# A change to a kernel

A Trainium2 kernel in Tile for eight cores. Each change is traced through the code before it is run; then its result is given, and at the end why.

## The inputs

From the reference program:

~~~python
D_MODEL = 1024
BATCH = 1
SEQ = 128
DEPTH = 1
DEC_BATCH = 1
DEC_SEQ = 2048
PAST_LEN = 128
GRID_W = 64
EPS = 1e-6
A_WIDTH = D_MODEL // 2
A_HEADS = 4
A_DV = A_WIDTH // A_HEADS
A_KWIDTH = A_WIDTH // 2
A_DK = A_KWIDTH // A_HEADS
A_RANK = 16
A_TAU = 16.0
A_CHUNK = 64
B_WIDTH = D_MODEL // 4
B_KSIZE = 31
C_WIDTH = D_MODEL // 4
C_HEADS = 4
C_HEAD_DIM = C_WIDTH // C_HEADS
C_CHUNK = 128
MIX_WIDTH = A_WIDTH + B_WIDTH + C_WIDTH
D_FF = 4 * D_MODEL
N_MOD = 6
IN_SPLITS = (
    A_KWIDTH,
    2 * A_KWIDTH,
    2 * A_KWIDTH + A_WIDTH,
    2 * A_KWIDTH + 2 * A_WIDTH,
    2 * A_KWIDTH + 2 * A_WIDTH + 2 * A_RANK,
    2 * A_KWIDTH + 2 * A_WIDTH + 2 * A_RANK + 2 * B_WIDTH,
)
IN_WIDTH = 2 * A_KWIDTH + 2 * A_WIDTH + 2 * A_RANK + 2 * B_WIDTH + 2 * C_WIDTH
kernel_name = "hybrid_gla_conformer_gmlp_diffusion_step"
_drawn_inputs = setup_float32
def setup_float32(seed: int = 0) -> dict:
    key = jax.random.key(0)
    ks = jax.random.split(key, 32)
    f32 = jnp.float32
    L = DEPTH
    def nrm(k, shape, scale):
        return jax.random.normal(k, shape, f32) * scale
    return {
        "x_prompt": nrm(ks[0], (BATCH, SEQ, D_MODEL), 1.0),
        "x_sample": nrm(ks[1], (DEC_BATCH, DEC_SEQ, D_MODEL), 1.0),
        "c": nrm(ks[2], (DEC_BATCH, D_MODEL), 1.0),
        "state_gla": nrm(ks[3], (DEC_BATCH, DEPTH, 2, A_HEADS, A_DK, A_DV), 1.0),
        "c_ctx": nrm(ks[4], (D_MODEL,), 1.0),
        "w_mod": nrm(ks[5], (L, D_MODEL, N_MOD * D_MODEL), 0.5 * D_MODEL ** -0.5),
        "b_mod": nrm(ks[6], (L, N_MOD * D_MODEL), 0.05),
        "norm1_g": 1.0 + nrm(ks[7], (L, D_MODEL), 0.05),
        "w_in": nrm(ks[8], (L, D_MODEL, IN_WIDTH), D_MODEL ** -0.5),
        "w_a_gate": nrm(ks[9], (L, 2, A_RANK, A_KWIDTH), A_RANK ** -0.5),
        "b_a_gate": nrm(ks[10], (L, 2, A_KWIDTH), 0.5),
        "a_norm_g": 1.0 + nrm(ks[11], (L, A_DV), 0.05),
        "w_dw": nrm(ks[12], (L, B_KSIZE, 1, B_WIDTH), B_KSIZE ** -0.5),
        "b_ln_g": 1.0 + nrm(ks[13], (L, B_WIDTH), 0.05),
        "b_ln_b": nrm(ks[14], (L, B_WIDTH), 0.05),
        "c_ln_g": 1.0 + nrm(ks[15], (L, C_WIDTH), 0.05),
        "c_ln_b": nrm(ks[16], (L, C_WIDTH), 0.05),
        "w_s": nrm(ks[17], (L, C_HEADS, C_CHUNK, C_CHUNK), C_CHUNK ** -0.5),
        "b_s": 1.0 + nrm(ks[18], (L, C_HEADS, C_CHUNK), 0.1),
        "w_out": nrm(ks[19], (L, MIX_WIDTH, D_MODEL), MIX_WIDTH ** -0.5),
        "norm2_g": 1.0 + nrm(ks[20], (L, D_MODEL), 0.05),
        "w_ff1": nrm(ks[21], (L, D_MODEL, D_FF), D_MODEL ** -0.5),
        "w_ff2": nrm(ks[22], (L, D_FF, D_MODEL), D_FF ** -0.5),
        "final_g": 1.0 + nrm(ks[23], (D_MODEL,), 0.05),
    }
def setup_float32(seed=0):
    import zlib
    import numpy as np
    out = dict(_drawn_inputs(seed))
    spreads = {}
    factors = {'state_gla': 8.0,
     'a_norm_g': 6.779,
     'b_ln_g': 8.0,
     'b_ln_b': 8.0,
     'c_ln_g': 8.0,
     'c_ln_b': 8.0,
     'b_s': 5.139,
     'norm2_g': 4.658}
    for name, (base, spread) in spreads.items():
        noise = np.random.default_rng([zlib.crc32(name.encode()), seed]).standard_normal(out[name].shape)
        drawn = base * np.exp(spread * noise) if base else spread * noise
        out[name] = __import__('jax').numpy.asarray(drawn.astype(out[name].dtype))
    for name, factor in factors.items():
        out[name] = (out[name] * factor).astype(out[name].dtype)
    return out
def setup_inputs():
    return {k: jnp.asarray(v).astype(jnp.bfloat16) for k, v in setup_float32(0).items()}
~~~

## The kernel

This version passes the check below. Parts that the changes do not touch are left out, as marked.

~~~python
import concourse.bass as bass
from concourse import mybir
BF = mybir.dt.bfloat16
F32 = mybir.dt.float32
AF = mybir.ActivationFunctionType
ALU = mybir.AluOpType
EPS = 1e-6
ALL = [list(range(8))]
def input_shard_spec():
    return {"x_sample": (None, ("core_a", "core_b", "hbm"), None)}
def kernel(tc, ins, outs):
    nc = tc.nc
    PE, ACT, DVE, POOL, SP = nc.tensor, nc.scalar, nc.vector, nc.gpsimd, nc.sync
    pid = nc.partition_id()
    y_prompt, y_sample, new_state = outs
    W_IN, W_OUT, W_F1 = 0, 41984, 41984 + 16384
    SYNC = mybir.DependencyInfo(mybir.DependencyClass.Sync, mybir.DependencyReason.DATA)
    def after(later, earlier, why):
        tc.add_manual_dep(later.ins, earlier.ins.name, SYNC, reason=why)
    with (
        tc.tile_pool(name="wp", bufs=1) as wp,
        tc.tile_pool(name="keep", bufs=1) as kp,
        tc.psum_pool(name="ps", bufs=8) as pp,
    ):
        def ps(shape, dtype=F32, name="ps"):
            return pp.tile(shape, dtype, name=name, tag="ps")
        def kt(shape, dtype, name):
            return kp.tile(shape, dtype, name=name, tag=name)
        mixer = tc.tile_pool(name="mixer", bufs=1)
        mp = mixer.__enter__()
        def mt(shape, dtype, name, bufs=None, tag=None):
            tag = tag or name
            return mp.tile(shape, dtype, name=name, tag=tag) if bufs is None else mp.tile(
                shape, dtype, name=name, tag=tag, bufs=bufs)
        def rstd(out, in_):
            ACT.activation(out=out, in_=in_, func=AF.Ln, bias=epsc[0:out.shape[0], :])
            ACT.activation(out=out, in_=out, func=AF.Exp, scale=-0.5)
# ... lines 38 to 42 left out
        DEPTH = 2
        gate = []
        def load(out, in_):
            d = SP.dma_start(out=out, in_=in_)
            if len(stream) >= DEPTH:
                after(d, stream[-DEPTH], "at most two weight loads in flight")
            elif gate:
                after(d, gate[0], "weights behind the first exchange")
            stream.append(d)
        xs = [mt([128, 1024], BF, f"x{i}") for i in range(3)]
        xo = mt([16, 1024], BF, "xo")
        vst = mt([96, 128], BF, "vst")
        wm1 = mt([128, 8, 256], BF, "wm1")
        wm2 = wp.tile([128, 8, 512], BF, name="wm2", offset=W_F1 + 16384)
        wmod = ins["w_mod"][0].rearrange("(k p) n -> p k n", p=128)
# ... lines 58 to 66 left out
        assert off == 93
        def vload(eng, key):
            src = ins[key]
            full = src[:] if len(src.shape) == 1 else src[:].flatten()
            n = 1
            for s in src.shape:
                n *= s
            eng.dma_start(out=vst[voff[key]:voff[key] + n // 128, :], in_=full.rearrange("(r p) -> r p", p=128))
# ... lines 75 to 79 left out
        SP.dma_start(out=wm1[:], in_=wmod[:, :, bass.ds(pid * 256, 256)])
        SP.dma_start(out=xs[0][:], in_=xsrc[0, 0:128, :])
        SP.dma_start(out=xs[1][:], in_=xsrc[0, 128:256, :])
        SP.dma_start(out=xs[2][:], in_=ins["x_prompt"][0])
        SP.dma_start(out=xo[:], in_=ins["x_prompt"][0, bass.ds(pid * 16, 16), :])
        for key in vkeys[2:]:
            vload(SP, key)
        ident = kt([128, 128], BF, "ident")
        POOL.memset(ident[:], 1.0)
        POOL.affine_select(out=ident[:], in_=ident[:], compare_op=ALU.is_equal, fill=0.0, base=0,
                           pattern=[[-1, 128]], channel_multiplier=1)
        def vec(key, i=0, n=1):
            return vT[:, voff[key] + i:voff[key] + i + n]
        vT = kt([128, 96], F32, "vT")
        warm = ps([128, 128])
        def keep_warm(n):
            for _ in range(n):
                PE.matmul(warm[:], ident[:], ident[:], start=True, stop=True)
# ... lines 98 to 104 left out
        DVE.tensor_single_scalar(out=chalf[:], in_=cps[:], scalar=0.5, op=ALU.mult)
        scT = mt([128, 2, 8], BF, "scT")
        DVE.scalar_tensor_tensor(out=scT[:].rearrange("p a b -> p (a b)"), in0=cth[:], scalar=1.0, in1=chalf[:],
                                 op0=ALU.add, op1=ALU.mult)
        def modpart(wm, n, name):
            mps = ps([2, n])
            for k in range(8):
                PE.matmul(mps[:], scT[:, :, k], wm[:, k, :], start=(k == 0), stop=(k == 7))
            mine = mt([2, n], BF, "mine" + name)
            gate.append(DVE.tensor_copy(out=mine[:], in_=mps[:]))
            every = mt([2, 8, n], BF, "every1", tag="evs") if name == "1" else wp.tile(
                [2, 8, n], BF, name="every2", offset=W_F1 + 16384 + 8192)
            with tc.collective(replica_groups=ALL, shared_outs=[every[:]], sems=1) as cc:
                (recv,) = cc.sems
                inc = cc.remote_dma_broadcast_einops(every[:], mine[:], remote_sem=recv, repeat="R p f -> S p R f")
                cc.wait_inc(recv, inc, acquire=[every[:]])
            return every
        def modT(every, n, base, name):
            nch = 8 * n // 128
            tps = ps([128, nch, 2])
            ev = every[:].rearrange("p r (h c) -> p (r h) c", c=128)
            for i in range(nch):
                PE.matmul(tps[:, i, :], ev[:, i, :], ident[0:2, 0:2], start=True, stop=True)
            t = kt([128, 2, nch], F32, "mod" + name)
            for w in range(2):
                DVE.tensor_tensor(out=t[:, w, :], in0=tps[:, :, w], in1=vec("b_mod", base, nch), op=ALU.add)
            return t
        ev1 = modpart(wm1, 256, "1")
        win = ins["w_in"][0].rearrange("(k p) n -> p k n", p=128)
        groups = {"lrglu": (1536, 2080), "k": (256, 512), "v": (512, 1024), "q": (0, 256),
                  "g": (1024, 1536), "uv": (2080, 2592)}
        wi = {}
        o = W_IN
        for g, (a, b) in groups.items():
            kk = 8 if b - a == 256 else 4
            wi[g] = []
            for h in range(8 // kk):
                t = wp.tile([128, kk, b - a], BF, name=f"wi_{g}{h}", offset=o)
                o += kk * (b - a) * 2
                wi[g].append(t)
        def load_win(g):
            a, b = groups[g]
            for h, t in enumerate(wi[g]):
                kk = t.shape[1]
                load(t[:], win[:, h * kk:(h + 1) * kk, a:b])
        def W(g, k, a, b):
            kk = wi[g][0].shape[1]
            return wi[g][k // kk][:, k % kk, a:b]
        load_win("lrglu")
        load_win("k")
        wg = mt([33, 512], BF, "wg")
        POOL.memset(wg[:], 0.0)
        SP.dma_start(out=wg[0:16, 0:256], in_=ins["w_a_gate"][0, 0])
        SP.dma_start(out=wg[16:32, 256:512], in_=ins["w_a_gate"][0, 1])
        SP.dma_start(out=wg[32:33, :], in_=ins["b_a_gate"][:].flatten().rearrange("(o n) -> o n", o=1))
        wdr = mt([8, 8, 4, 32], BF, "wdr")
        POOL.memset(wdr[:], 0.0)
        wds = ins["w_dw"][0].rearrange("t o (g c) -> t (o g) c", c=32)
        for t in range(4):
            n = 8 if t < 3 else 7
            SP.dma_start(out=wdr[0:n, :, t, :], in_=wds[t::4])
        load_win("v")
        for h in range(2):
            load(wm2[:, 4 * h:4 * h + 4, :], wmod[:, 4 * h:4 * h + 4, bass.ds(2048 + pid * 512, 512)])
        load_win("q")
        wsr = mt([128, 4, 128], BF, "wsr")
        SP.dma_start(out=wsr[:], in_=ins["w_s"][0].rearrange("h p q -> p h q"))
        bsb = mt([128, 2, 128], BF, "bsb")
        for g in range(2):
            SP.dma_start(out=bsb[g * 64:(g + 1) * 64], in_=ins["b_s"][0].rearrange("(ct g) p -> g ct p", g=2)[g]
                         .partition_broadcast(64))
        load_win("g")
        lng = mt([128, 256], BF, "lng")
        lnb = mt([128, 256], BF, "lnb")
        SP.dma_start(out=lng[:], in_=ins["c_ln_g"][0].partition_broadcast(128))
        SP.dma_start(out=lnb[:], in_=ins["c_ln_b"][0].partition_broadcast(128))
        s0 = mt([128, 4, 128], BF, "s0")
        sg = ins["state_gla"][0, 0].rearrange("z (hp g) d v -> z hp g d v", g=2)
        for z in range(2):
            for hp in range(2):
                SP.dma_start(out=s0[:, z * 2 + hp, :], in_=sg[z, hp].rearrange("g d v -> (g d) v"))
        load_win("uv")
        wo = []
        for q in range(4):
            t = wp.tile([128, 2, 1024], BF, name=f"wo{q}", offset=W_OUT + q * 4096)
            load(t[:], ins["w_out"][0].rearrange("(k p) n -> p k n", p=128)[:, 2 * q:2 * q + 2, :])
            wo.append(t)
        f1 = []
        f1s = ins["w_ff1"][0].rearrange("(k p) n -> p k n", p=128)
        def load_f1(j):
            base = W_F1 + j * 16384 if j < 3 else W_IN
            for q in range(4):
                t = wp.tile([128, 8, 256], BF, name=f"f1_{j}{q}", offset=base + q * 4096)
                c0 = j * 1024 + q * 256
                load(t[:], f1s[:, :, c0:c0 + 256])
                f1.append(t)
# ... lines 201 to 203 left out
        POOL.affine_select(out=msk[:, 0, :], in_=msk[:, 0, :], compare_op=ALU.is_ge, fill=0.0, base=0,
                           pattern=[[1, 128]], channel_multiplier=-1)
        POOL.affine_select(out=msk[:, 1, :], in_=msk[:, 1, :], compare_op=ALU.is_ge, fill=0.0, base=0,
                           pattern=[[-1, 128]], channel_multiplier=1)
        half = mt([128, 2], BF, "half")
        POOL.memset(half[:], 1.0 / 16)
        POOL.affine_select(out=half[:, 0:1], in_=half[:, 0:1], compare_op=ALU.is_ge, fill=0.0, base=63,
                           pattern=[[0, 1]], channel_multiplier=-1)
        POOL.affine_select(out=half[:, 1:2], in_=half[:, 1:2], compare_op=ALU.is_ge, fill=0.0, base=-64,
                           pattern=[[0, 1]], channel_multiplier=1)
        half32 = mt([128, 2], F32, "half32")
        DVE.tensor_copy(out=half32[:], in_=half[:])
# ... lines 216 to 226 left out
        DVE.tensor_tensor(out=cen_d[:], in0=ident[:], in1=cen_o[:], op=ALU.add)
        ones_d = kt([128, 128], BF, "ones_d")
# ... lines 229 to 234 left out
        DVE.tensor_copy(out=mcore[:], in_=cmpt[:, :, bass.ds(7 - pid, 8)])
        msko = mt([128, 2, 16], BF, "msko")
        DVE.tensor_copy(out=msko[:], in_=msk[:, :, bass.ds(pid * 16, 16)])
        vps = ps([128, 96], BF)
        PE.transpose(vps[:, 0:93], vst[0:93, :], ident[0:93, 0:93])
        DVE.tensor_copy(out=vT[:, 0:93], in_=vps[:, 0:93])
# ... lines 241 to 251 left out
        xh = mt([128, 8, 384], BF, "xh")
# ... lines 253 to 264 left out
        for k in range(8):
# ... lines 266 to 270 left out
            else:
                ACT.activation(out=hT[:, k, 272:400], in_=xh[:, k, 256:384], func=AF.Identity,
                               scale=A1[:, 1, k:k + 1], bias=m1[:, 1, k:k + 1])
        DVE.tensor_copy(out=hT[:, :, 0:16], in_=hT[:, :, bass.ds(272 + pid * 16, 16)])
        def zT(grp, c0, n=128, a=16, b=400):
            p = ps([n, b - a])
            for k in range(8):
                PE.matmul(p[:], W(grp, k, c0, c0 + n), hT[:, k, a:b], start=(k == 0), stop=(k == 7))
            return p
        mod32 = mt([128, 32], BF, "mod32")
        DVE.tensor_tensor(out=mod32[:], in0=ident[:, 0:32], in1=ident[:, 32:64], op=ALU.add)
        for g in range(2, 4):
            DVE.tensor_tensor(out=mod32[:], in0=mod32[:], in1=ident[:, 32 * g:32 * g + 32], op=ALU.add)
        cwp = ps([128, 8, 8])
        for g in range(8):
            PE.matmul(cwp[:, g, :], wdr[:, g].rearrange("q t c -> q (t c)"), ident[0:8, 0:8], start=True, stop=True)
        cw = mt([128, 8, 8], BF, "cw")
        DVE.tensor_single_scalar(out=cw[:], in_=cwp[:], scalar=0.5, op=ALU.mult)
        dgw = wp.tile([128, 8, 8, 32], BF, name="dgw", offset=W_F1 + 2 * 16384)
        for g in range(8):
            POOL.tensor_tensor(out=dgw[:, g], in0=mod32[:].unsqueeze(1).to_broadcast([128, 8, 32]),
                               in1=cw[:, g].unsqueeze(2).to_broadcast([128, 8, 32]), op=ALU.mult)
        xcpad = mt([128, 2, 476], BF, "xcpad")
        POOL.memset(xcpad[:], 0.0)
        xcp = mt([128, 2, 158], BF, "xcp")
        POOL.memset(xcp[:], 0.0)
        ths = []
        for ct in range(2):
            pb = zT("lrglu", 32 + 256 + ct * 128)
            th = mt([128, 384], BF, "th", bufs=2)
            ACT.activation(out=th[:], in_=pb[:], func=AF.Tanh, scale=0.5)
            ths.append(th)
        lrT = mt([33, 384], BF, "lrT")
        POOL.memset(lrT[32:33, :], 1.0)
        p = zT("lrglu", 0, 32)
        ACT.copy(out=lrT[0:32, :], in_=p[:])
        for ct in range(2):
            th = ths[ct]
            pa = zT("lrglu", 32 + ct * 128)
            rowsv = xcpad[:, ct, 0:470].rearrange("p (r s) -> p r s", s=94)[:, 0:4, 15:79]
            DVE.scalar_tensor_tensor(out=rowsv, in0=th[:, 0:256].rearrange("p (r s) -> p r s", s=64), scalar=1.0,
                                     in1=pa[:, 0:256].rearrange("p (r s) -> p r s", s=64), op0=ALU.add, op1=ALU.mult)
            DVE.scalar_tensor_tensor(out=xcp[:, ct, 15:143], in0=th[:, 256:384], scalar=1.0, in1=pa[:, 256:384],
                                     op0=ALU.add, op1=ALU.mult)
            DVE.tensor_copy(out=xcpad[:, ct, 376:422], in_=xcp[:, ct, bass.ds(pid * 16, 46)])
        xim = wp.tile([128, 8, 472], BF, name="xim", offset=W_F1 + 2 * 16384 + 4096)
        xcd = nc.dram_tensor("xcd", (8, 32, 476), BF)
        SP.dma_start(out=xcd[:].rearrange("(a g) c l -> (g c) a l", a=2), in_=xcpad[:])
        for t in range(4):
            SP.dma_start(out=xim[t * 32:(t + 1) * 32], in_=xcd[:, :, t:t + 472].rearrange("g c l -> c g l"))
        nc.scalar.preload_act_table_set("natural_log_exp_and_others")
        la = []
        for c in range(3):
            lp = ps([128, 512])
            PE.matmul(lp[:], lrT[:, c * 128:(c + 1) * 128], wg[:], start=True, stop=True)
            lx = mt([128, 512], F32, "lx", bufs=2)
            ACT.activation(out=lx[:], in_=lp[:], func=AF.Abs)
            ACT.activation(out=lx[:], in_=lx[:], func=AF.Exp, scale=-1.0)
            ACT.activation(out=lx[:], in_=lx[:], func=AF.Ln, bias=1.0)
# ... lines 330 to 337 left out
        for c in range(3):
# ... lines 339 to 342 left out
            t = mt([128, 512], BF, f"vN{c}")
            DVE.tensor_copy(out=t[:], in_=p[:])
            vN.append(t)
        xT = kt([128, 8, 272], BF, "xT")
        for k in range(8):
            tp = ps([128, 272], BF)
            PE.transpose(tp[:, 0:16], xo[:, k * 128:(k + 1) * 128], ident[0:16, 0:16])
            for i in range(2):
                PE.transpose(tp[:, 16 + i * 128:16 + (i + 1) * 128], xs[i][:, k * 128:(k + 1) * 128], ident[:])
            DVE.tensor_copy(out=xT[:, k, :], in_=tp[:])
        et = mt([128, 3, 4, 2], F32, "et")
        tot = ps([128, 3, 4, 2])
        bps = []
        for c in range(3):
            bp = ps([128, 4, 128])
            for zh in range(4):
                PE.matmul(bp[:, zh, :], la[c][:, zh * 128:(zh + 1) * 128], tri[:, zh // 2, :], start=True, stop=True)
            for zh in range(4):
                PE.matmul(tot[:, c, zh, :], la[c][:, zh * 128:(zh + 1) * 128], half[:], start=True, stop=True)
# ... lines 362 to 380 left out
        D = mt([128, 2, 4], F32, "D")
# ... lines 382 to 384 left out
        for hp in range(2):
            p = zT("q", hp * 128, 128, 0, 272)
            ACT.mul(out=qT[:, hp, :], in_=p[:], mul=0.125)
        def sums(c):
            ke = mt([128, 4, 128], BF, "ke", bufs=2)
            for zh in range(4):
                DVE.tensor_scalar(out=ke[:, zh, :], in0=kd[c][:, zh, :], scalar1=es[:, c, zh:zh + 1], scalar2=None,
                                  op0=ALU.mult)
            kp_ = ps([128, 4, 128], BF)
            for zh in range(4):
                PE.transpose(kp_[:, zh, :], ke[:, zh, :], ident[:])
            kn = mt([128, 4, 128], BF, "kn", bufs=2)
            (DVE.tensor_copy if c % 2 else ACT.copy)(out=kn[:], in_=kp_[:])
            kv = ps([128, 4, 128])
            for zh in range(4):
                for g in range(2):
                    h = 2 * (zh % 2) + g
                    PE.matmul(kv[g * 64:g * 64 + 64, zh, :], kn[:, zh, g * 64:g * 64 + 64],
                              vN[c][:, h * 128:(h + 1) * 128], start=True, stop=True)
            return kv
        msg = mt([128, 4, 129], BF, "msg")
        A0s = mt([128, 4, 128], F32, "A0s", tag="x0")
        kv0, kv1 = sums(0), sums(1)
        kvs = (kv0, kv1)
        for z in range(2):
            near, far = z, 1 - z
            ACT.copy(out=A0s[:, 2 * z:2 * z + 2, :], in_=kvs[near][:, 2 * z:2 * z + 2, :])
            for zh in range(2 * z, 2 * z + 2):
                DVE.scalar_tensor_tensor(out=msg[:, zh, 0:128], in0=A0s[:, zh, :], scalar=et[:, far, zh, 1 - z:2 - z],
                                         in1=kvs[far][:, zh, :], op0=ALU.mult, op1=ALU.add)
        DVE.tensor_tensor(out=msg[:, :, 128], in0=D[:, 0, :], in1=D[:, 1, :], op=ALU.mult)
# ... lines 416 to 418 left out
            inc = cc.remote_dma_broadcast_einops(evs[:], msg[:].rearrange("p a b -> p (a b)"), remote_sem=recv,
                                                 repeat="R p f -> S p R f")
            cc.wait_inc(recv, inc, acquire=[evs[:]])
        ev2 = modpart(wm2, 512, "2")
        kv2 = sums(2)
        Ap = mt([128, 4, 128], BF, "Ap", tag="x1")
        ACT.copy(out=Ap[:], in_=kv2[:])
        ns = new_state[0, 0].rearrange("z (hp g) d v -> z hp g d v", g=2)
        qd = []
        for c in range(3):
            ep = mt([128, 4, 128], BF, "ep", bufs=2)
            ACT.activation(out=ep[:], in_=bps[c][:], func=AF.Exp)
            n = 16 if c == 2 else 128
            q0 = 0 if c == 2 else 16 + c * 128
            tq = mt([128, 4, n], BF, f"qd{c}")
            for z in range(2):
                e = ep[:, 2 * z:2 * z + 2, bass.ds(pid * 16, 16)] if c == 2 else ep[:, 2 * z:2 * z + 2, :]
                DVE.tensor_tensor(out=tq[:, 2 * z:2 * z + 2, :], in0=e, in1=qT[:, :, q0:q0 + n], op=ALU.mult)
            qd.append(tq)
        for z in range(2):
            for hp in range(2):
                SP.dma_start(out=ns[z, hp].rearrange("g d v -> (g d) v"), in_=Ap[:, z * 2 + hp, :])
        nc.scalar.preload_act_table_set("gelu_apprx_tanh_and_others")
        mixT = kt([128, 8, 272], BF, "mixT")
        ybf = mt([128, 2, 272], BF, "ybf")
        def conv(ct):
            yp = ps([128, 5, 64])
            for q in range(8):
                for g in range(4):
                    xr = xim[:, 4 * ct + g, 0:470].rearrange("p (r s) -> p r s", s=94)[:, :, 4 * q:4 * q + 64]
                    PE.matmul(yp[32 * g:32 * g + 32], dgw[:, 4 * ct + g, q, :], xr, start=(q == 0), stop=(q == 7))
            ypf = yp[:].rearrange("p a b -> p (a b)")
            ACT.copy(out=ybf[:, ct, 16:272], in_=ypf[:, 0:256])
            ACT.copy(out=ybf[:, ct, 0:16], in_=ypf[:, 256:272])
        han = mt([128, 1], F32, "han")
        DVE.tensor_single_scalar(out=han[:], in_=vec("a_norm_g"), scalar=0.5, op=ALU.mult)
        G = mt([128, 4, 272], BF, "G")
        for h in range(4):
            p = zT("g", h * 128, 128, 0, 272)
            th = mt([128, 272], BF, "th", bufs=2)
            ACT.activation(out=th[:], in_=p[:], func=AF.Tanh, scale=0.5)
            gt = mt([128, 272], BF, "gt", bufs=2)
            DVE.scalar_tensor_tensor(out=gt[:], in0=th[:], scalar=1.0, in1=p[:], op0=ALU.add, op1=ALU.mult)
            DVE.tensor_scalar(out=G[:, h, :], in0=gt[:], scalar1=han[:], scalar2=None, op0=ALU.mult)
        am = [[None, None] for _ in range(3)]
        for c in range(3):
            n = 16 if c == 2 else 128
            m = msko if c == 2 else msk
            for g in range(2):
                sl = slice(g * 64, g * 64 + 64)
# ... lines 469 to 477 left out
        tp = ps([128, 4, 128], BF)
        for h in range(4):
            PE.transpose(tp[:, h, :], wsr[:, h, :], ident[:])
        DVE.tensor_copy(out=wsT[:], in_=tp[:])
        wso = mt([128, 4, 16], BF, "wso")
        DVE.tensor_copy(out=wso[:], in_=wsT[:, :, bass.ds(pid * 16, 16)])
        bso = mt([128, 2, 16], BF, "bso")
        DVE.tensor_copy(out=bso[:], in_=bsb[:, :, bass.ds(pid * 16, 16)])
        uT = mt([128, 2, 272], BF, "uT")
        vga = mt([128, 3, 256], F32, "vga", tag="xh")
        vgs = [vga[:, c, :] for c in range(3)]
        mv = mt([128, 3, 2], F32, "mv")
        for c in range(3):
            p = ps([128, 256])
            for k in range(8):
                PE.matmul(p[:], hT[:, k, 16 + c * 128:16 + (c + 1) * 128], W("uv", k, 256, 512), start=(k == 0),
                          stop=(k == 7))
            vg = vgs[c]
# ... lines 496 to 499 left out
        rv = mt([128, 3], F32, "rv")
        DVE.tensor_single_scalar(out=rv[:], in_=mv[:, :, 1], scalar=EPS, op=ALU.add)
        POOL.tensor_tensor(out=rv[:], in0=rv[:], in1=mhalf[:].to_broadcast([128, 3]), op=ALU.pow)
        for ct in range(2):
            p = zT("uv", ct * 128, 128, 0, 272)
            ACT.activation(out=uT[:, ct, :], in_=p[:], func=AF.Gelu_apprx_tanh)
        conv(0)
        conv(1)
        nc.scalar.preload_act_table_set("natural_log_exp_and_others")
        for c in range(3):
            vn = mt([128, 256], BF, "vn", bufs=2)
            DVE.tensor_scalar(out=vn[:], in0=vgs[c], scalar1=mv[:, c, 0:1], scalar2=rv[:, c:c + 1],
                              op0=ALU.subtract, op1=ALU.mult)
            DVE.tensor_tensor(out=vn[:], in0=vn[:], in1=lng[:], op=ALU.mult)
            DVE.tensor_tensor(out=vn[:], in0=vn[:], in1=lnb[:], op=ALU.add)
# ... lines 515 to 525 left out
        Wt = mt([128, 9, 4], F32, "Wt")
# ... lines 527 to 531 left out
        with tc.high_priority():
# ... lines 533 to 543 left out
            DVE.tensor_tensor(out=Wt[:, 8, 0:2], in0=sfx[:, 0, 0:2], in1=Dm[:, 0, 0:2], op=ALU.mult)
            DVE.tensor_tensor(out=Wt[:, 8, 2:4], in0=sfx[:, 7, 2:4], in1=Dm[:, 7, 2:4], op=ALU.mult)
            for z in range(2):
                zz = slice(2 * z, 2 * z + 2)
                DVE.tensor_tensor(out=Wt[:, 0:8, zz], in0=sfx[:, 0:8, zz],
                                  in1=mcore[:, z, :].unsqueeze(2).to_broadcast([128, 8, 2]), op=ALU.mult)
        Sp = ps([128, 4, 128])
        nd = 0
        for zh in range(4):
            for j in range(9):
                dj = mt([128, 128], BF, "dj", bufs=8)
                if nd % 3 == 2:
                    POOL.tensor_scalar(out=dj[:], in0=ident[:], scalar1=Wt[:, j, zh:zh + 1], scalar2=None, op0=ALU.mult)
                else:
                    DVE.tensor_scalar(out=dj[:], in0=ident[:], scalar1=Wt[:, j, zh:zh + 1], scalar2=None, op0=ALU.mult)
                nd += 1
                src = ed[:, j, zh, 0:128] if j < 8 else s0[:, zh, :]
                PE.matmul(Sp[:, zh, :], dj[:], src, start=(j == 0), stop=(j == 8))
        sqc = mt([128, 2, 272], BF, "sqc")
        ycs = mt([128, 2, 272], BF, "ycs")
        for ct in range(2):
            yc = ps([128, 272])
            PE.matmul(yc[:], cen_d[:], ybf[:, ct, :], start=True, stop=False)
            PE.matmul(yc[:], cen_o[:], ybf[:, 1 - ct, :], start=False, stop=True)
            ACT.activation(out=sqc[:, ct, :], in_=yc[:], func=AF.Square)
            DVE.tensor_copy(out=ycs[:, ct, :], in_=yc[:])
        var = ps([128, 272])
        for ct in range(2):
# ... lines 572 to 574 left out
        for ct in range(2):
            yn = mt([128, 272], BF, "yn", bufs=2)
            DVE.tensor_tensor(out=yn[:], in0=ycs[:, ct, :], in1=rsc[:], op=ALU.mult)
            zc = mt([128, 272], BF, "zc", bufs=2)
            DVE.tensor_scalar(out=zc[:], in0=yn[:], scalar1=vec("b_ln_g", ct), scalar2=vec("b_ln_b", ct),
                              op0=ALU.mult, op1=ALU.add)
            ez = mt([128, 272], F32, "ez", bufs=2, tag="lx")
            DVE.tensor_single_scalar(out=ez[:], in_=zc[:], scalar=-80.0, op=ALU.max)
            ACT.activation(out=ez[:], in_=ez[:], func=AF.Exp, scale=-1.0)
            DVE.tensor_single_scalar(out=ez[:], in_=ez[:], scalar=1.0, op=ALU.add)
            DVE.reciprocal(out=ez[:], in_=ez[:])
            DVE.tensor_tensor(out=mixT[:, 4 + ct, :], in0=ez[:], in1=zc[:], op=ALU.mult)
        eD = mt([128, 4], F32, "eD")
        for z in range(2):
            zz = slice(2 * z, 2 * z + 2)
            far, near = (1, 0) if z == 0 else (0, 1)
            DVE.tensor_tensor(out=eD[:, zz], in0=D[:, near, zz], in1=et[:, far, zz, z], op=ALU.mult)
            for hp in range(2):
# ... lines 593 to 637 left out
        with tc.tile_pool(name="late", bufs=1, reuse_waits="tile") as lp_:
            def lt(shape, dtype, name, bufs=None, tag=None):
                tag = tag or name
                return lp_.tile(shape, dtype, name=name, tag=tag) if bufs is None else lp_.tile(
                    shape, dtype, name=name, tag=tag, bufs=bufs)
            f2 = []
            f2s = ins["w_ff2"][0].rearrange("(k p) n -> p k n", p=128)
            for j in range(16):
                if j < 4:
                    t = wp.tile([128, 2, 1024], BF, name=f"f2_{j}", offset=W_IN + 16384 + j * 4096)
# ... lines 648 to 651 left out
            GRP = ((0, 144), (144, 272))
            SEG = (((1, 0, 16), (0, 16, 144)), ((0, 144, 272),))
            x1T = lt([128, 8, 272], F32, "x1T")
            h2T = [lt([128, 8, b - a], BF, f"h2T{n}") for n, (a, b) in enumerate(GRP)]
            def w_out(n):
                a0, b0 = GRP[n]
                ms2 = ps([128, b0 - a0])
# ... lines 659 to 669 left out
                return ms2
            def norm2(n, ms2):
                a0, b0 = GRP[n]
                rs2 = lt([128, b0 - a0], F32, f"rs2{n}")
                rstd(rs2[:], ms2[:])
                for k in range(8):
                    xn = lt([128, b0 - a0], F32, "xn", bufs=2)
                    DVE.tensor_tensor(out=xn[:], in0=x1T[:, k, a0:b0], in1=rs2[:], op=ALU.mult)
                    for w, a, b in SEG[n]:
                        ACT.activation(out=h2T[n][:, k, a - a0:b - a0], in_=xn[:, a - a0:b - a0], func=AF.Identity,
                                       scale=A2[:, w, k:k + 1], bias=m2[:, w, 8 + k:9 + k])
            aT = [lt([128, 32, b - a], BF, f"aT{n}") for n, (a, b) in enumerate(GRP)]
            def ff1(n, j):
                a0, b0 = GRP[n]
                p = ps([128, b0 - a0])
                w1 = f1[j // 2]
                c0 = (j % 2) * 128
                for k in range(8):
                    PE.matmul(p[:], w1[:, k, c0:c0 + 128], h2T[n][:, k, :], start=(k == 0), stop=(k == 7))
                r = lt([128, b0 - a0], BF, f"r{n}", bufs=3)
                ACT.activation(out=r[:], in_=p[:], func=AF.Relu)
                DVE.tensor_tensor(out=aT[n][:, j, :], in0=r[:], in1=r[:], op=ALU.mult)
# ... lines 692 to 702 left out
            OUT = (((16, 144), (0, 16)), ((144, 272),))
            evn = 0
            for n, (a0, b0) in enumerate(GRP):
                ssq = ps([128, 2])
                yps = [ps([b - a, 1024], BF) for a, b in OUT[n]]
                for i in range(8):
                    p = ps([128, b0 - a0])
                    for j in range(32):
                        PE.matmul(p[:], f2[j // 2][:, j % 2, i * 128:(i + 1) * 128], aT[n][:, j, :], start=(j == 0),
                                  stop=(j == 31))
                    x2 = lt([128, b0 - a0], F32, f"x2{n}", bufs=2)
                    for w, a, b in SEG[n]:
                        DVE.scalar_tensor_tensor(out=x2[:, a - a0:b - a0], in0=p[:, a - a0:b - a0],
                                                 scalar=m2[:, w, 24 + i:25 + i], in1=x1T[:, i, a:b], op0=ALU.mult,
                                                 op1=ALU.add)
                    sq = lt([128, b0 - a0], BF, f"sq{n}", bufs=2)
                    ACT.activation(out=sq[:], in_=x2[:], func=AF.Square)
                    xg = lt([128, b0 - a0], BF, f"xg{n}", bufs=2)
                    DVE.tensor_scalar(out=xg[:], in0=x2[:], scalar1=vec("final_g", i), scalar2=None, op0=ALU.mult)
                    for o, (a, b) in enumerate(OUT[n]):
                        PE.matmul(ssq[0:b - a, o:o + 1], sq[:, a - a0:b - a0], ones_d[:, 0:1],
                                  start=(i == 0 and o == 0), stop=(i == 7), skip_group_check=True)
                        PE.transpose(yps[o][:, i * 128:(i + 1) * 128], xg[:, a - a0:b - a0], ident[:])
                for o, (a, b) in enumerate(OUT[n]):
                    q = b - a
                    rs3 = lt([128, 1], F32, f"rs3{evn}")
                    rstd(rs3[0:q, :], ssq[0:q, o:o + 1])
                    y = lt([q, 1024], BF, f"y{evn}")
                    ACT.mul(out=y[:, 0:512], in_=yps[o][:, 0:512], mul=rs3[0:q, :])
                    DVE.tensor_scalar(out=y[:, 512:1024], in0=yps[o][:, 512:1024], scalar1=rs3[0:q, :], scalar2=None,
                                      op0=ALU.mult)
                    e = wp.tile([q, 8, 1024], BF, name=f"evY{evn}", offset=W_F1 + evn * 16384)
# ... lines 735 to 745 left out
~~~

## The check

Each version is built for the chip and then run in the instruction-level simulator with its race detector on. The run must end, and the outputs must be finite and agree with the reference within bounds. A version can fail by a data race, a semaphore race, a deadlock, NaN or inf, wrong values, a read of memory that it has not written, or a refusal by the build. The simulator fills memory that was never written with NaN and refuses most reads of bytes that still belong to an earlier tile. Tile gives a tile its slot at its first write; tiles of one tag take their slots in the order in which the code first writes them, while other ready work may be reordered; a deadlock over slots is found when the kernel is built.

## Change 1, to the kernel above

~~~diff
--- before.py
+++ after.py
@@ -131,12 +131,12 @@
             return t
         ev1 = modpart(wm1, 256, "1")
         win = ins["w_in"][0].rearrange("(k p) n -> p k n", p=128)
-        groups = {"lrglu": (1536, 2080), "k": (256, 512), "v": (512, 1024), "q": (0, 256),
-                  "g": (1024, 1536), "uv": (2080, 2592)}
+        groups = {"lr": (1536, 1568), "k": (256, 512), "v": (512, 1024), "q": (0, 256), "glu": (1568, 2080),
+                  "uv": (2080, 2592), "g": (1024, 1536)}
         wi = {}
         o = W_IN
         for g, (a, b) in groups.items():
-            kk = 8 if b - a == 256 else 4
+            kk = 8 if b - a <= 256 else 4
             wi[g] = []
             for h in range(8 // kk):
                 t = wp.tile([128, kk, b - a], BF, name=f"wi_{g}{h}", offset=o)
@@ -150,40 +150,41 @@
         def W(g, k, a, b):
             kk = wi[g][0].shape[1]
             return wi[g][k // kk][:, k % kk, a:b]
-        load_win("lrglu")
+        load_win("lr")
         load_win("k")
         wg = mt([33, 512], BF, "wg")
         POOL.memset(wg[:], 0.0)
         SP.dma_start(out=wg[0:16, 0:256], in_=ins["w_a_gate"][0, 0])
         SP.dma_start(out=wg[16:32, 256:512], in_=ins["w_a_gate"][0, 1])
         SP.dma_start(out=wg[32:33, :], in_=ins["b_a_gate"][:].flatten().rearrange("(o n) -> o n", o=1))
+        load_win("v")
+        load_win("q")
+        load_win("glu")
         wdr = mt([8, 8, 4, 32], BF, "wdr")
         POOL.memset(wdr[:], 0.0)
         wds = ins["w_dw"][0].rearrange("t o (g c) -> t (o g) c", c=32)
         for t in range(4):
             n = 8 if t < 3 else 7
             SP.dma_start(out=wdr[0:n, :, t, :], in_=wds[t::4])
-        load_win("v")
-        for h in range(2):
-            load(wm2[:, 4 * h:4 * h + 4, :], wmod[:, 4 * h:4 * h + 4, bass.ds(2048 + pid * 512, 512)])
-        load_win("q")
         wsr = mt([128, 4, 128], BF, "wsr")
         SP.dma_start(out=wsr[:], in_=ins["w_s"][0].rearrange("h p q -> p h q"))
         bsb = mt([128, 2, 128], BF, "bsb")
         for g in range(2):
             SP.dma_start(out=bsb[g * 64:(g + 1) * 64], in_=ins["b_s"][0].rearrange("(ct g) p -> g ct p", g=2)[g]
                          .partition_broadcast(64))
-        load_win("g")
+        load_win("uv")
         lng = mt([128, 256], BF, "lng")
         lnb = mt([128, 256], BF, "lnb")
         SP.dma_start(out=lng[:], in_=ins["c_ln_g"][0].partition_broadcast(128))
         SP.dma_start(out=lnb[:], in_=ins["c_ln_b"][0].partition_broadcast(128))
+        for h in range(2):
+            load(wm2[:, 4 * h:4 * h + 4, :], wmod[:, 4 * h:4 * h + 4, bass.ds(2048 + pid * 512, 512)])
+        load_win("g")
         s0 = mt([128, 4, 128], BF, "s0")
         sg = ins["state_gla"][0, 0].rearrange("z (hp g) d v -> z hp g d v", g=2)
         for z in range(2):
             for hp in range(2):
                 SP.dma_start(out=s0[:, z * 2 + hp, :], in_=sg[z, hp].rearrange("g d v -> (g d) v"))
-        load_win("uv")
         wo = []
         for q in range(4):
             t = wp.tile([128, 2, 1024], BF, name=f"wo{q}", offset=W_OUT + q * 4096)
@@ -277,47 +278,10 @@
             for k in range(8):
                 PE.matmul(p[:], W(grp, k, c0, c0 + n), hT[:, k, a:b], start=(k == 0), stop=(k == 7))
             return p
-        mod32 = mt([128, 32], BF, "mod32")
-        DVE.tensor_tensor(out=mod32[:], in0=ident[:, 0:32], in1=ident[:, 32:64], op=ALU.add)
-        for g in range(2, 4):
-            DVE.tensor_tensor(out=mod32[:], in0=mod32[:], in1=ident[:, 32 * g:32 * g + 32], op=ALU.add)
-        cwp = ps([128, 8, 8])
-        for g in range(8):
-            PE.matmul(cwp[:, g, :], wdr[:, g].rearrange("q t c -> q (t c)"), ident[0:8, 0:8], start=True, stop=True)
-        cw = mt([128, 8, 8], BF, "cw")
-        DVE.tensor_single_scalar(out=cw[:], in_=cwp[:], scalar=0.5, op=ALU.mult)
-        dgw = wp.tile([128, 8, 8, 32], BF, name="dgw", offset=W_F1 + 2 * 16384)
-        for g in range(8):
-            POOL.tensor_tensor(out=dgw[:, g], in0=mod32[:].unsqueeze(1).to_broadcast([128, 8, 32]),
-                               in1=cw[:, g].unsqueeze(2).to_broadcast([128, 8, 32]), op=ALU.mult)
-        xcpad = mt([128, 2, 476], BF, "xcpad")
-        POOL.memset(xcpad[:], 0.0)
-        xcp = mt([128, 2, 158], BF, "xcp")
-        POOL.memset(xcp[:], 0.0)
-        ths = []
-        for ct in range(2):
-            pb = zT("lrglu", 32 + 256 + ct * 128)
-            th = mt([128, 384], BF, "th", bufs=2)
-            ACT.activation(out=th[:], in_=pb[:], func=AF.Tanh, scale=0.5)
-            ths.append(th)
         lrT = mt([33, 384], BF, "lrT")
         POOL.memset(lrT[32:33, :], 1.0)
-        p = zT("lrglu", 0, 32)
+        p = zT("lr", 0, 32)
         ACT.copy(out=lrT[0:32, :], in_=p[:])
-        for ct in range(2):
-            th = ths[ct]
-            pa = zT("lrglu", 32 + ct * 128)
-            rowsv = xcpad[:, ct, 0:470].rearrange("p (r s) -> p r s", s=94)[:, 0:4, 15:79]
-            DVE.scalar_tensor_tensor(out=rowsv, in0=th[:, 0:256].rearrange("p (r s) -> p r s", s=64), scalar=1.0,
-                                     in1=pa[:, 0:256].rearrange("p (r s) -> p r s", s=64), op0=ALU.add, op1=ALU.mult)
-            DVE.scalar_tensor_tensor(out=xcp[:, ct, 15:143], in0=th[:, 256:384], scalar=1.0, in1=pa[:, 256:384],
-                                     op0=ALU.add, op1=ALU.mult)
-            DVE.tensor_copy(out=xcpad[:, ct, 376:422], in_=xcp[:, ct, bass.ds(pid * 16, 46)])
-        xim = wp.tile([128, 8, 472], BF, name="xim", offset=W_F1 + 2 * 16384 + 4096)
-        xcd = nc.dram_tensor("xcd", (8, 32, 476), BF)
-        SP.dma_start(out=xcd[:].rearrange("(a g) c l -> (g c) a l", a=2), in_=xcpad[:])
-        for t in range(4):
-            SP.dma_start(out=xim[t * 32:(t + 1) * 32], in_=xcd[:, :, t:t + 472].rearrange("g c l -> c g l"))
         nc.scalar.preload_act_table_set("natural_log_exp_and_others")
         la = []
         for c in range(3):
@@ -343,13 +307,6 @@
             t = mt([128, 512], BF, f"vN{c}")
             DVE.tensor_copy(out=t[:], in_=p[:])
             vN.append(t)
-        xT = kt([128, 8, 272], BF, "xT")
-        for k in range(8):
-            tp = ps([128, 272], BF)
-            PE.transpose(tp[:, 0:16], xo[:, k * 128:(k + 1) * 128], ident[0:16, 0:16])
-            for i in range(2):
-                PE.transpose(tp[:, 16 + i * 128:16 + (i + 1) * 128], xs[i][:, k * 128:(k + 1) * 128], ident[:])
-            DVE.tensor_copy(out=xT[:, k, :], in_=tp[:])
         et = mt([128, 3, 4, 2], F32, "et")
         tot = ps([128, 3, 4, 2])
         bps = []
@@ -403,7 +360,8 @@
                               vN[c][:, h * 128:(h + 1) * 128], start=True, stop=True)
             return kv
         msg = mt([128, 4, 129], BF, "msg")
-        A0s = mt([128, 4, 128], F32, "A0s", tag="x0")
+        buf = mt([128, 1536], F32, "buf", tag="xh")
+        A0s = buf[:, 0:512].rearrange("p (z v) -> p z v", z=4)
         kv0, kv1 = sums(0), sums(1)
         kvs = (kv0, kv1)
         for z in range(2):
@@ -419,9 +377,8 @@
             inc = cc.remote_dma_broadcast_einops(evs[:], msg[:].rearrange("p a b -> p (a b)"), remote_sem=recv,
                                                  repeat="R p f -> S p R f")
             cc.wait_inc(recv, inc, acquire=[evs[:]])
-        ev2 = modpart(wm2, 512, "2")
         kv2 = sums(2)
-        Ap = mt([128, 4, 128], BF, "Ap", tag="x1")
+        Ap = mt([128, 4, 128], BF, "Ap", tag="en1")
         ACT.copy(out=Ap[:], in_=kv2[:])
         ns = new_state[0, 0].rearrange("z (hp g) d v -> z hp g d v", g=2)
         qd = []
@@ -439,6 +396,50 @@
             for hp in range(2):
                 SP.dma_start(out=ns[z, hp].rearrange("g d v -> (g d) v"), in_=Ap[:, z * 2 + hp, :])
         nc.scalar.preload_act_table_set("gelu_apprx_tanh_and_others")
+        xcpad = mt([128, 2, 476], BF, "xcpad")
+        POOL.memset(xcpad[:], 0.0)
+        xcp = mt([128, 2, 158], BF, "xcp")
+        POOL.memset(xcp[:], 0.0)
+        ths = []
+        for ct in range(2):
+            pb = zT("glu", 256 + ct * 128)
+            th = mt([128, 384], BF, "th", bufs=2)
+            ACT.activation(out=th[:], in_=pb[:], func=AF.Tanh, scale=0.5)
+            ths.append(th)
+        for ct in range(2):
+            th = ths[ct]
+            pa = zT("glu", ct * 128)
+            rowsv = xcpad[:, ct, 0:470].rearrange("p (r s) -> p r s", s=94)[:, 0:4, 15:79]
+            DVE.scalar_tensor_tensor(out=rowsv, in0=th[:, 0:256].rearrange("p (r s) -> p r s", s=64), scalar=1.0,
+                                     in1=pa[:, 0:256].rearrange("p (r s) -> p r s", s=64), op0=ALU.add, op1=ALU.mult)
+            DVE.scalar_tensor_tensor(out=xcp[:, ct, 15:143], in0=th[:, 256:384], scalar=1.0, in1=pa[:, 256:384],
+                                     op0=ALU.add, op1=ALU.mult)
+            DVE.tensor_copy(out=xcpad[:, ct, 376:422], in_=xcp[:, ct, bass.ds(pid * 16, 46)])
+        xim = wp.tile([128, 8, 472], BF, name="xim", offset=W_F1 + 2 * 16384 + 4096)
+        xcd = nc.dram_tensor("xcd", (8, 32, 476), BF)
+        SP.dma_start(out=xcd[:].rearrange("(a g) c l -> (g c) a l", a=2), in_=xcpad[:])
+        for t in range(4):
+            SP.dma_start(out=xim[t * 32:(t + 1) * 32], in_=xcd[:, :, t:t + 472].rearrange("g c l -> c g l"))
+        mod32 = mt([128, 32], BF, "mod32")
+        DVE.tensor_tensor(out=mod32[:], in0=ident[:, 0:32], in1=ident[:, 32:64], op=ALU.add)
+        for g in range(2, 4):
+            DVE.tensor_tensor(out=mod32[:], in0=mod32[:], in1=ident[:, 32 * g:32 * g + 32], op=ALU.add)
+        cwp = ps([128, 8, 8])
+        for g in range(8):
+            PE.matmul(cwp[:, g, :], wdr[:, g].rearrange("q t c -> q (t c)"), ident[0:8, 0:8], start=True, stop=True)
+        cw = mt([128, 8, 8], BF, "cw")
+        DVE.tensor_single_scalar(out=cw[:], in_=cwp[:], scalar=0.5, op=ALU.mult)
+        dgw = wp.tile([128, 8, 8, 32], BF, name="dgw", offset=W_F1 + 2 * 16384)
+        for g in range(8):
+            POOL.tensor_tensor(out=dgw[:, g], in0=mod32[:].unsqueeze(1).to_broadcast([128, 8, 32]),
+                               in1=cw[:, g].unsqueeze(2).to_broadcast([128, 8, 32]), op=ALU.mult)
+        xT = kt([128, 8, 272], BF, "xT")
+        for k in range(8):
+            tp = ps([128, 272], BF)
+            PE.transpose(tp[:, 0:16], xo[:, k * 128:(k + 1) * 128], ident[0:16, 0:16])
+            for i in range(2):
+                PE.transpose(tp[:, 16 + i * 128:16 + (i + 1) * 128], xs[i][:, k * 128:(k + 1) * 128], ident[:])
+            DVE.tensor_copy(out=xT[:, k, :], in_=tp[:])
         mixT = kt([128, 8, 272], BF, "mixT")
         ybf = mt([128, 2, 272], BF, "ybf")
         def conv(ct):
@@ -450,16 +451,6 @@
             ypf = yp[:].rearrange("p a b -> p (a b)")
             ACT.copy(out=ybf[:, ct, 16:272], in_=ypf[:, 0:256])
             ACT.copy(out=ybf[:, ct, 0:16], in_=ypf[:, 256:272])
-        han = mt([128, 1], F32, "han")
-        DVE.tensor_single_scalar(out=han[:], in_=vec("a_norm_g"), scalar=0.5, op=ALU.mult)
-        G = mt([128, 4, 272], BF, "G")
-        for h in range(4):
-            p = zT("g", h * 128, 128, 0, 272)
-            th = mt([128, 272], BF, "th", bufs=2)
-            ACT.activation(out=th[:], in_=p[:], func=AF.Tanh, scale=0.5)
-            gt = mt([128, 272], BF, "gt", bufs=2)
-            DVE.scalar_tensor_tensor(out=gt[:], in0=th[:], scalar=1.0, in1=p[:], op0=ALU.add, op1=ALU.mult)
-            DVE.tensor_scalar(out=G[:, h, :], in0=gt[:], scalar1=han[:], scalar2=None, op0=ALU.mult)
         am = [[None, None] for _ in range(3)]
         for c in range(3):
             n = 16 if c == 2 else 128
@@ -484,7 +475,7 @@
         bso = mt([128, 2, 16], BF, "bso")
         DVE.tensor_copy(out=bso[:], in_=bsb[:, :, bass.ds(pid * 16, 16)])
         uT = mt([128, 2, 272], BF, "uT")
-        vga = mt([128, 3, 256], F32, "vga", tag="xh")
+        vga = buf[:, 512:1280].rearrange("p (c w) -> p c w", c=3)
         vgs = [vga[:, c, :] for c in range(3)]
         mv = mt([128, 3, 2], F32, "mv")
         for c in range(3):
@@ -503,6 +494,17 @@
         for ct in range(2):
             p = zT("uv", ct * 128, 128, 0, 272)
             ACT.activation(out=uT[:, ct, :], in_=p[:], func=AF.Gelu_apprx_tanh)
+        ev2 = modpart(wm2, 512, "2")
+        han = mt([128, 1], F32, "han")
+        DVE.tensor_single_scalar(out=han[:], in_=vec("a_norm_g"), scalar=0.5, op=ALU.mult)
+        G = mt([128, 4, 272], BF, "G")
+        for h in range(4):
+            p = zT("g", h * 128, 128, 0, 272)
+            th = mt([128, 272], BF, "th", bufs=2)
+            ACT.activation(out=th[:], in_=p[:], func=AF.Tanh, scale=0.5)
+            gt = mt([128, 272], BF, "gt", bufs=2)
+            DVE.scalar_tensor_tensor(out=gt[:], in0=th[:], scalar=1.0, in1=p[:], op0=ALU.add, op1=ALU.mult)
+            DVE.tensor_scalar(out=G[:, h, :], in0=gt[:], scalar1=han[:], scalar2=None, op0=ALU.mult)
         conv(0)
         conv(1)
         nc.scalar.preload_act_table_set("natural_log_exp_and_others")
@@ -548,17 +550,21 @@
                 DVE.tensor_tensor(out=Wt[:, 0:8, zz], in0=sfx[:, 0:8, zz],
                                   in1=mcore[:, z, :].unsqueeze(2).to_broadcast([128, 8, 2]), op=ALU.mult)
         Sp = ps([128, 4, 128])
-        nd = 0
+        Wb = mt([128, 9, 4], BF, "Wb")
+        DVE.tensor_copy(out=Wb[:], in_=Wt[:])
+        djs = []
+        for j in range(9):
+            if j < 4:
+                dj = wp.tile([128, 4, 128], BF, name=f"dj{j}", offset=W_F1 + 2 * 16384 + 11648 + j * 1024)
+            else:
+                dj = mt([128, 4, 128], BF, f"dj{j}", bufs=2, tag=("ke", "ke", "kn", "kn", "ep")[j - 4])
+            DVE.tensor_tensor(out=dj[:], in0=ident[:].unsqueeze(1).to_broadcast([128, 4, 128]),
+                              in1=Wb[:, j, :].unsqueeze(2).to_broadcast([128, 4, 128]), op=ALU.mult)
+            djs.append(dj)
         for zh in range(4):
             for j in range(9):
-                dj = mt([128, 128], BF, "dj", bufs=8)
-                if nd % 3 == 2:
-                    POOL.tensor_scalar(out=dj[:], in0=ident[:], scalar1=Wt[:, j, zh:zh + 1], scalar2=None, op0=ALU.mult)
-                else:
-                    DVE.tensor_scalar(out=dj[:], in0=ident[:], scalar1=Wt[:, j, zh:zh + 1], scalar2=None, op0=ALU.mult)
-                nd += 1
                 src = ed[:, j, zh, 0:128] if j < 8 else s0[:, zh, :]
-                PE.matmul(Sp[:, zh, :], dj[:], src, start=(j == 0), stop=(j == 8))
+                PE.matmul(Sp[:, zh, :], djs[j][:, zh, :], src, start=(j == 0), stop=(j == 8))
         sqc = mt([128, 2, 272], BF, "sqc")
         ycs = mt([128, 2, 272], BF, "ycs")
         for ct in range(2):
@@ -579,10 +585,11 @@
             DVE.tensor_scalar(out=zc[:], in0=yn[:], scalar1=vec("b_ln_g", ct), scalar2=vec("b_ln_b", ct),
                               op0=ALU.mult, op1=ALU.add)
             ez = mt([128, 272], F32, "ez", bufs=2, tag="lx")
-            DVE.tensor_single_scalar(out=ez[:], in_=zc[:], scalar=-80.0, op=ALU.max)
+            DVE.scalar_tensor_tensor(out=ez[:], in0=zc[:], scalar=-1.0, in1=zc[:], op0=ALU.mult, op1=ALU.max)
             ACT.activation(out=ez[:], in_=ez[:], func=AF.Exp, scale=-1.0)
-            DVE.tensor_single_scalar(out=ez[:], in_=ez[:], scalar=1.0, op=ALU.add)
-            DVE.reciprocal(out=ez[:], in_=ez[:])
+            ACT.activation(out=ez[:], in_=ez[:], func=AF.Ln, bias=1.0)
+            DVE.scalar_tensor_tensor(out=ez[:], in0=zc[:], scalar=0.0, in1=ez[:], op0=ALU.min, op1=ALU.subtract)
+            ACT.activation(out=ez[:], in_=ez[:], func=AF.Exp)
             DVE.tensor_tensor(out=mixT[:, 4 + ct, :], in0=ez[:], in1=zc[:], op=ALU.mult)
         eD = mt([128, 4], F32, "eD")
         for z in range(2):
@@ -705,11 +712,19 @@
             for n, (a0, b0) in enumerate(GRP):
                 ssq = ps([128, 2])
                 yps = [ps([b - a, 1024], BF) for a, b in OUT[n]]
+                def tail(i, sq, xg):
+                    for o, (a, b) in enumerate(OUT[n]):
+                        PE.matmul(ssq[0:b - a, o:o + 1], sq[:, a - a0:b - a0], ones_d[:, 0:1],
+                                  start=(i == 0 and o == 0), stop=(i == 7), skip_group_check=True)
+                        PE.transpose(yps[o][:, i * 128:(i + 1) * 128], xg[:, a - a0:b - a0], ident[:])
+                done = None
                 for i in range(8):
                     p = ps([128, b0 - a0])
                     for j in range(32):
                         PE.matmul(p[:], f2[j // 2][:, j % 2, i * 128:(i + 1) * 128], aT[n][:, j, :], start=(j == 0),
                                   stop=(j == 31))
+                    if done:
+                        tail(*done)
                     x2 = lt([128, b0 - a0], F32, f"x2{n}", bufs=2)
                     for w, a, b in SEG[n]:
                         DVE.scalar_tensor_tensor(out=x2[:, a - a0:b - a0], in0=p[:, a - a0:b - a0],
@@ -719,10 +734,8 @@
                     ACT.activation(out=sq[:], in_=x2[:], func=AF.Square)
                     xg = lt([128, b0 - a0], BF, f"xg{n}", bufs=2)
                     DVE.tensor_scalar(out=xg[:], in0=x2[:], scalar1=vec("final_g", i), scalar2=None, op0=ALU.mult)
-                    for o, (a, b) in enumerate(OUT[n]):
-                        PE.matmul(ssq[0:b - a, o:o + 1], sq[:, a - a0:b - a0], ones_d[:, 0:1],
-                                  start=(i == 0 and o == 0), stop=(i == 7), skip_group_check=True)
-                        PE.transpose(yps[o][:, i * 128:(i + 1) * 128], xg[:, a - a0:b - a0], ident[:])
+                    done = (i, sq, xg)
+                tail(*done)
                 for o, (a, b) in enumerate(OUT[n]):
                     q = b - a
                     rs3 = lt([128, 1], F32, f"rs3{evn}")
~~~

### Trace

**Step 1. Hunks in order.**
- `groups`: "lrglu" splits into "lr" (32 columns) and "glu" (512). Order in `wp` changes, and `kk` becomes 8 for widths `<= 256`.
- Loads: order lr, k, v, q, glu, uv, wm2, g on SP, all through `stream`. `wdr` moves.
- The GLU block, `xcpad`, `xim`, `xcd`, `dgw` and `xT` move below the `ns` stores.
- `A0s` and `vga` become views of one tile `buf`, tag "xh". `Ap` moves from tag "x1" to "en1".
- `modpart(wm2, 512, "2")` and the `G` loop move below `uT`.
- `dj`: nine [128,4,128] tiles, four in `wp`, five in tags ke, ke, kn, kn, ep. New `Wb`.
- `ez`: sigmoid through exp and ln.
- Final loop: `tail` deferred by one trip.

**Step 2. Weight layout.** Bytes per partition: lr 8·32·2 = 512, k 4096, v 2·4096, q 4096, glu 8192, uv 8192, g 8192. The sum is 41472, below `W_OUT` = 41984. For lr, `kk = 8` gives one tile, and `load_win` copies `win[:, 0:8, 1536:1568]` into [128,8,32]. `zT("lr", 0, 32)` takes columns 0 to 32. For glu, `W("glu", 5, 256, 384)` picks tile 1, row 1. The old column 32+256+ct·128 of a group starting at 1536 is absolute 1824+ct·128; the new one is 1568+256+ct·128, which is the same. `pa`: 1536+32 = 1568, also the same.

**Step 3. Can the load stream stall on itself?** The first load has `len(stream) = 0` and waits on `gate[0]`, the copy of the first `modpart`, which needs only `wm1` and `scT`. Each load from the third on waits for `stream[-2]`. All groups, `wm2` and `wo` go into bytes never used before, so none waits for compute to free its bytes. `wdr` needs only a POOL memset ahead of its DMAs. The second `gate.append` is never read. The stream progresses.

**Step 4. `buf` against `xh`.** `xh` is 8·384·2 = 6144 bytes and `buf` is 1536·4 = 6144. The printed readers of `xh` end in the `hT` loop, before the first write `ACT.copy(out=A0s[:, 2 * z:...])`. `A0s` uses floats 0 to 512, and both halves are copied (z = 0 and 1) before `in0=A0s[:, zh, :]` for that half. `vga` uses 512 to 1280, disjoint. Its writer is in left-out lines 496 to 499, reached through `vg = vgs[c]` as before. Does releasing `xh` depend on anything after `buf`? The printed lines show no such reader.

**Step 5. `xs`, `xo` and `Ap`.** `xT` now reads `xs[0]`, `xs[1]` and `xo` much later. Previously `A0s` took tag "x0" and `Ap` took "x1", which would now block: `A0s` written before the transposes that release `x0`. Both were retagged, so that cycle is absent. Tag "en1" belongs to left-out code; whether its earlier tile is read after `Ap` is not shown. If the tag is new, it costs only 1024 bytes. The verdict does not rest on it.

**Step 6. GLU block, moved.** `hT` is still live. `th` (two slots) holds both `ths` until their `scalar_tensor_tensor`; then `G` takes the slots in trip order, a chain with no cycle. `xcpad` and `xcp` are zeroed before the partial writes, then `xcpad[:, ct, 376:422]` is filled, then the SP store to `xcd`, then four reads into `xim`. `xim` sits at +4096 with 8·472·2 = 7552 bytes, ending at +11648; `dgw` is 0 to 4096. Both are written before `conv(0)`. `wdr` is fully covered: row 7 of t = 3 keeps its memset zero. Tanh runs after the gelu preload, the set under which the old `G` loop already ran Tanh.

**Step 7. Second exchange.** `wm2` is at W_F1+16384, `every2` 8192 above it, both inside f1_1. `ev2` has no printed reader between its old and new place. All eight cores still run the exchanges in the same order: every1, evs, every2. `f1.append` order forces `load_f1(1)` before `load_f1(2)`. The call places are left out, as is the `modT` call on `ev2`.

**Step 8. PSUM slots, eight of tag ps.** In the `sums` region the live ones are three `bps`, `kv0`, `kv1` and a short `kp_`: six, and the moved `mps` only relieves it. `bps` are read out by `ep` before the GLU tiles. Those (`pb`, `pa`, `cwp`, `tp`) each have one immediate evacuation by ACT or DVE, none of which needs a later ps tile. A left-out long-lived tile cannot be excluded, but no printed cycle appears.

**Step 9. `dj` tiles.** j = 0: offset +11648; j = 3: +14720 to +15744, below 16384, and above `xim`. Does `load_f1(2)` come first in the code? If it did, `dj` would wait for f1_2, whose readers come later. f1_2 also covers `dgw` and `xim`; whether the call follows `dj` lies in left-out lines. j = 4, 5 take both "ke" slots, after the three `ke` of `sums`, freed by PE transposes. j = 6, 7 take "kn", freed by the `kv` matmuls. j = 8 takes one "ep" slot, freed by `tq`. All are 1024 bytes, equal to the tag. All nine live until zh = 3, and nothing in their production needs a tenth slot.

**Step 10. `dj` values.** `Wt` is fully written: rows 0 to 8 for both `zz`, and row 8 in two halves. `Wb` rounds to bf16; 1.0 times that is what the old bf16 output of ident·Wt held. The diagonal is `ident` broadcast on dim 1, `Wb` on dim 2: `djs[j][p, zh, p] = Wt[p, j, zh]`. The DVE operands all start at partition 0, one quadrant, so the Trainium skill's VectorE rule on two SBUF inputs in different quadrants is not touched. `Sp` groups run zh by zh; a later `start` clears only bits, and the earlier group is complete.

**Step 11. `ez`.** max(−z, z) = |z|; exp(−|z|) lies in (0, 1]; ln(1+·) is at most 0.69; min(z, 0) minus that is log sigmoid; exp gives the sigmoid. At z = −200: exp underflows to 0, ln gives 0, exp(−200) gives 0, finite. At z = 5: 0 − 0.0067, exp 0.9933, right. The in-place `in1=ez` matches element for element. Exp and Ln share natural_log_exp_and_others, as the Trainium skill's ScalarE page on activation LUTs states.

**Step 12. Deferred `tail`.** i = 0: `done` is None. i = 1: `tail(0)` follows p(1)'s matmuls, then `sq(1)` takes the second slot. i = 2: `tail(1)`, then `sq(2)` reuses the slot of trip 0, already read. After i = 7, `tail(7)` carries `stop`. The closure uses the current `n`, `a0`, `ssq` and `yps`, since the last tail runs inside the same trip of n. `ssq` start occurs once at i = 0, o = 0; the o = 1 column finds cleared bits and overwrites, as the PSUM page states. Banks for n = 0: p0, p1, `ssq`, two `yps`, p2: six. With n = 1 beginning, the older three free through ACT and DVE without needing n = 1.

**Step 13. Space.** The mixer loses the 8·256-byte "dj" tag and gains 72 bytes of `Wb`; `wp` keeps its extent. No growth of weight.

**Step 14. Weighing.** No printed line shows a fault. The riskiest new access is `dj0` to `dj3` inside f1_2's bytes: against `xim` it is closed by the offset 11648 = 4096 + 7552; the order against `load_f1(2)` stays unseen, as does the last reader of the old "en1". If either were wrong, a slot deadlock at build would be the form. The forecast is a pass.

Verdict before the run: it passes the check (chance of passing: 82 in 100).

### Result

The version passed the check.

## Why change 1 passed

A near version deadlocked:

~~~text
concourse.bass_interp.DeadlockException: Deadlock detected!
Tile A0s_580 (needed by I-623, InstTensorCopy from kernel.py::368) is waiting for a slot of tag 'x0' of pool 'mixer' (bufs=1); all of that tag's slots are held by x0_117.
Tile f1_10_1362 (needed by I-1363, InstDMACopy from kernel.py::46) is waiting for a slot of tag 'offset=74752 bytes=4096 bufs=1 align_bytes=32' of pool 'wp' (bufs=1); live tiles on the bytes of that tag's free slots: wm2_123.
Tile f1_11_1364 (needed by I-1365, InstDMACopy from kernel.py::46) is waiting for a slot of tag 'offset=78848 bytes=4096 bufs=1 align_bytes=32' of pool 'wp' (bufs=1); live tiles on the bytes of that tag's free slots: wm2_123.
[cut]
~~~

From that version to this one:

~~~diff
--- before.py
+++ after.py
@@ -361,5 +361,6 @@
             return kv
         msg = mt([128, 4, 129], BF, "msg")
-        A0s = mt([128, 4, 128], F32, "A0s", tag="x0")
+        buf = mt([128, 1536], F32, "buf", tag="xh")
+        A0s = buf[:, 0:512].rearrange("p (z v) -> p z v", z=4)
         kv0, kv1 = sums(0), sums(1)
         kvs = (kv0, kv1)
@@ -378,5 +379,5 @@
             cc.wait_inc(recv, inc, acquire=[evs[:]])
         kv2 = sums(2)
-        Ap = mt([128, 4, 128], BF, "Ap", tag="x1")
+        Ap = mt([128, 4, 128], BF, "Ap", tag="en1")
         ACT.copy(out=Ap[:], in_=kv2[:])
         ns = new_state[0, 0].rearrange("z (hp g) d v -> z hp g d v", g=2)
@@ -475,5 +476,5 @@
         DVE.tensor_copy(out=bso[:], in_=bsb[:, :, bass.ds(pid * 16, 16)])
         uT = mt([128, 2, 272], BF, "uT")
-        vga = mt([128, 3, 256], F32, "vga", tag="xh")
+        vga = buf[:, 512:1280].rearrange("p (c w) -> p c w", c=3)
         vgs = [vga[:, c, :] for c in range(3)]
         mv = mt([128, 3, 2], F32, "mv")
@@ -585,8 +586,9 @@
                               op0=ALU.mult, op1=ALU.add)
             ez = mt([128, 272], F32, "ez", bufs=2, tag="lx")
-            DVE.tensor_single_scalar(out=ez[:], in_=zc[:], scalar=-80.0, op=ALU.max)
+            DVE.scalar_tensor_tensor(out=ez[:], in0=zc[:], scalar=-1.0, in1=zc[:], op0=ALU.mult, op1=ALU.max)
             ACT.activation(out=ez[:], in_=ez[:], func=AF.Exp, scale=-1.0)
             ACT.activation(out=ez[:], in_=ez[:], func=AF.Ln, bias=1.0)
-            ACT.activation(out=ez[:], in_=ez[:], func=AF.Exp, scale=-1.0)
+            DVE.scalar_tensor_tensor(out=ez[:], in0=zc[:], scalar=0.0, in1=ez[:], op0=ALU.min, op1=ALU.subtract)
+            ACT.activation(out=ez[:], in_=ez[:], func=AF.Exp)
             DVE.tensor_tensor(out=mixT[:, 4 + ct, :], in0=ez[:], in1=zc[:], op=ALU.mult)
         eD = mt([128, 4], F32, "eD")
~~~

The place that could break is the moved `xT` loop. Its transposes of `xs[i]` now stand after the code that builds `msg`, so `x0` and `x1` stay live much longer. In the earlier kernel `A0s` sat on tag "x0" and `Ap` on "x1", and that was safe because the `xT` loop came first and released both.

The near version kept those tags after the move. Its message says `A0s_580` waits for a slot of tag 'x0' held by `x0_117`, with bufs=1. `x0` can only be released after the transposes, which stand later. The return leg is not named in the message: likely the transposes wait for ps slots and earlier work that stands behind `A0s`. `Ap` on "x1" had the same shape, but the printed part of the message does not name it. The waits of `f1_10_1362` and `f1_11_1364` for `wm2_123` are likely consequences, since `modpart(wm2, 512, "2")` stands still later.

Here `buf = mt([128, 1536], F32, "buf", tag="xh")` holds `A0s` and `vga`, and `xh`'s last printed reader, the `hT` loop, precedes it. `Ap` went to "en1". The deciding rule, from the code and the message: a new tile of a bufs=1 tag must not be first written ahead of the instruction that releases the tag's holder when that instruction in turn waits behind the new tile.

On a chip. No chip run of this version is shown, and a pass in the simulator leaves that open.

The trace in hindsight. The forecast was right. Step 5 decided it: it saw that "x0" and "x1" would now block and that both were retagged; step 4 closed the new home, 6144 bytes on 6144.

Step 8 is false in "each have one immediate evacuation": `pa` has two DVE reads, of `[:, 0:256]` and `[:, 256:384]`. Its count also leaves out `warm`, whose last use is not printed.

The pass settles the doubts over "en1", over `load_f1(2)` against `dj` and over left-out ps tiles, as far as this build and simulation go. Those parts of steps 5, 8 and 9 rested on left-out lines.

To carry over. When a block that last reads a bufs=1 tile is moved later, look for every other tile of that tile's tag first written before the block's new place. Retag such a tile onto bytes whose last reader still stands ahead of it.
